# Re-layout of the MLP-phase SBUF tiles: weight-sum buffers, hidden and accumulator tiles, residual rows and the final square scratch

A Trainium2 kernel in raw Bass, reviewed for correctness before it was run.

## The reference

~~~python
import jax, jax.numpy as jnp
from jax import lax
import numpy as np
D_MODEL = 2048
BATCH = 1
SEQ = 256
DEPTH = 1
EPS = 1e-6
Q_BLOCK = 128
NEG = -1e30
MLA_HEADS = 8
MLA_Q_RANK = 512
MLA_KV_RANK = 256
MLA_NOPE = 128
MLA_ROPE = 64
MLA_V = 128
ROPE_THETA = 10000.0
NSA_HEADS = 16
NSA_KV_GROUPS = 2
NSA_HPG = NSA_HEADS // NSA_KV_GROUPS
NSA_DK = 64
NSA_DV = 64
CMP_LEN = 32
CMP_STRIDE = 16
CMP_HIDDEN = 256
SEL_LEN = 64
SEL_TOPK = 16
WINDOW = 512
FORCE_BONUS = 1e4
NSA_KV_WIDTH = NSA_KV_GROUPS * (NSA_DK + NSA_DV)
MIX_WIDTH = MLA_HEADS * MLA_V + NSA_HEADS * NSA_DV
MLP_HIDDEN = 4 * D_MODEL
IN_SIZES = (MLA_Q_RANK, MLA_KV_RANK, MLA_ROPE, NSA_HEADS * NSA_DK,
            NSA_KV_WIDTH, NSA_KV_WIDTH, NSA_KV_WIDTH, 3 * NSA_HEADS)
IN_WIDTH = sum(IN_SIZES)
kernel_name = "hybrid_mla_nsa_block"
def rmsnorm(x, w):
    xf = x.astype(jnp.float32)
    y = xf * lax.rsqrt(jnp.mean(xf * xf, axis=-1, keepdims=True) + EPS)
    return (y * w.astype(jnp.float32)).astype(x.dtype)
def _split_cols(t, sizes):
    offs = np.cumsum(sizes)[:-1].tolist()
    return jnp.split(t, offs, axis=-1)
def rope_cos_sin(positions, dim):
    inv = 1.0 / (ROPE_THETA ** (jnp.arange(0, dim, 2, dtype=jnp.float32) / dim))
    ang = positions.astype(jnp.float32)[..., None] * inv
    return jnp.cos(ang), jnp.sin(ang)
def apply_rope(x, cos, sin):
    xf = x.astype(jnp.float32)
    half = xf.shape[-1] // 2
    x1, x2 = xf[..., :half], xf[..., half:]
    return jnp.concatenate([x1 * cos - x2 * sin, x2 * cos + x1 * sin], axis=-1).astype(x.dtype)
def alibi_slopes(n):
    start = 2.0 ** (-8.0 / n)
    return start ** jnp.arange(1, n + 1, dtype=jnp.float32)
def masked_softmax(s, mask):
    p = jax.nn.softmax(jnp.where(mask, s, NEG), axis=-1)
    return jnp.where(mask, p, 0.0)
def mla_attention(c_q, c_kv, k_rope, positions, q_norm_w, w_uq, kv_norm_w, w_ukv):
    B, T, _ = c_q.shape
    q = (rmsnorm(c_q, q_norm_w) @ w_uq).reshape(B, T, MLA_HEADS, MLA_NOPE + MLA_ROPE)
    q_nope, q_pe = q[..., :MLA_NOPE], q[..., MLA_NOPE:]
    kv = (rmsnorm(c_kv, kv_norm_w) @ w_ukv).reshape(B, T, MLA_HEADS, MLA_NOPE + MLA_V)
    k_nope, v = kv[..., :MLA_NOPE], kv[..., MLA_NOPE:]
    cos, sin = rope_cos_sin(positions, MLA_ROPE)
    q_pe = apply_rope(q_pe, cos[:, :, None], sin[:, :, None])
    k_pe = apply_rope(k_rope, cos, sin)
    scale = (MLA_NOPE + MLA_ROPE) ** -0.5
    nb = T // Q_BLOCK
    qn_b = jnp.moveaxis(q_nope.reshape(B, nb, Q_BLOCK, MLA_HEADS, MLA_NOPE), 1, 0)
    qp_b = jnp.moveaxis(q_pe.reshape(B, nb, Q_BLOCK, MLA_HEADS, MLA_ROPE), 1, 0)
    kpos = jnp.arange(T)
    def block(args):
        i, qn, qp = args
        s = (jnp.einsum('bqhd,bkhd->bhqk', qn, k_nope)
             + jnp.einsum('bqhd,bkd->bhqk', qp, k_pe)).astype(jnp.float32) * scale
        qpos = i * Q_BLOCK + jnp.arange(Q_BLOCK)
        p = masked_softmax(s, kpos[None, :] <= qpos[:, None])
        return jnp.einsum('bhqk,bkhd->bqhd', p.astype(v.dtype), v)
    out = lax.map(block, (jnp.arange(nb), qn_b, qp_b))
    return jnp.moveaxis(out, 0, 1).reshape(B, T, MLA_HEADS * MLA_V)
def nsa_attention(q, kv_cmp, kv_slc, kv_win, gate_logits,
                  cmp_pos_k, cmp_pos_v, cmp_w1_k, cmp_w2_k, cmp_w1_v, cmp_w2_v):
    B, T, _ = q.shape
    G, HG = NSA_KV_GROUPS, NSA_HPG
    q = q.reshape(B, T, G, HG, NSA_DK)
    gates = jax.nn.sigmoid(gate_logits.astype(jnp.float32)).reshape(B, T, G, HG, 3).astype(q.dtype)
    def kv_split(kv):
        kv = kv.reshape(B, T, G, NSA_DK + NSA_DV)
        return kv[..., :NSA_DK], kv[..., NSA_DK:]
    k_c, v_c = kv_split(kv_cmp)
    k_s, v_s = kv_split(kv_slc)
    k_w, v_w = kv_split(kv_win)
    n_cmp = (T - CMP_LEN) // CMP_STRIDE + 1
    cmp_start = jnp.arange(n_cmp) * CMP_STRIDE
    cmp_end = cmp_start + CMP_LEN - 1
    tok_idx = cmp_start[:, None] + jnp.arange(CMP_LEN)[None, :]
    def compress(t, pos, w1, w2):
        blk = t[:, tok_idx] + pos[None, None, :, None, :]
        blk = blk.transpose(0, 1, 3, 2, 4).reshape(B, n_cmp, G, CMP_LEN * t.shape[-1])
        return jax.nn.gelu(blk @ w1) @ w2
    k_cmp = compress(k_c, cmp_pos_k, cmp_w1_k, cmp_w2_k)
    v_cmp = compress(v_c, cmp_pos_v, cmp_w1_v, cmp_w2_v)
    n_sel = T // SEL_LEN
    top_k = min(SEL_TOPK, n_sel)
    sel_start = jnp.arange(n_sel) * SEL_LEN
    overlap = ((cmp_start[:, None] <= sel_start[None, :] + SEL_LEN - 1)
               & (cmp_end[:, None] >= sel_start[None, :])).astype(jnp.float32)
    slopes = alibi_slopes(NSA_HEADS).reshape(G, HG)[None, :, :, None, None]
    k_s_g = k_s.transpose(0, 2, 1, 3)
    v_s_g = v_s.transpose(0, 2, 1, 3)
    k_w_pad = jnp.pad(k_w, ((0, 0), (WINDOW, 0), (0, 0), (0, 0)))
    v_w_pad = jnp.pad(v_w, ((0, 0), (WINDOW, 0), (0, 0), (0, 0)))
    scale = NSA_DK ** -0.5
    gather = jax.vmap(jax.vmap(lambda src, idx: src[idx]))
    blk_ids = jnp.arange(n_sel)
    nb = T // Q_BLOCK
    q_b = jnp.moveaxis(q.reshape(B, nb, Q_BLOCK, G, HG, NSA_DK), 1, 0)
    g_b = jnp.moveaxis(gates.reshape(B, nb, Q_BLOCK, G, HG, 3), 1, 0)
    def block(args):
        i, qb, gb = args
        qpos = i * Q_BLOCK + jnp.arange(Q_BLOCK)
        s = jnp.einsum('bqghd,bngd->bghqn', qb, k_cmp).astype(jnp.float32) * scale
        dist = qpos[:, None] - cmp_end[None, :]
        s = s - slopes * dist.astype(jnp.float32)
        p_c = masked_softmax(s, dist >= 0)
        o_c = jnp.einsum('bghqn,bngd->bqghd', p_c.astype(v_cmp.dtype), v_cmp)
        imp = jnp.einsum('bghqn,ns->bgqs', p_c, overlap)
        cur = qpos // SEL_LEN
        forced = ((blk_ids[None, :] == 0) | (blk_ids[None, :] == cur[:, None])
                  | (blk_ids[None, :] == cur[:, None] - 1)).astype(jnp.float32)
        score = jnp.where(blk_ids[None, :] <= cur[:, None], imp + FORCE_BONUS * forced, NEG)
        top_val, top_idx = lax.top_k(score, top_k)
        tok = (top_idx[..., None] * SEL_LEN + jnp.arange(SEL_LEN)).reshape(B, G, Q_BLOCK, top_k * SEL_LEN)
        blk_ok = jnp.repeat(top_val > NEG * 0.5, SEL_LEN, axis=-1)
        k_sel = gather(k_s_g, tok)
        v_sel = gather(v_s_g, tok)
        s = jnp.einsum('bqghd,bgqmd->bghqm', qb, k_sel).astype(jnp.float32) * scale
        dist = qpos[None, None, :, None] - tok
        s = s - slopes * dist[:, :, None].astype(jnp.float32)
        p_s = masked_softmax(s, ((dist >= 0) & blk_ok)[:, :, None])
        o_s = jnp.einsum('bghqm,bgqmd->bqghd', p_s.astype(v_sel.dtype), v_sel)
        kw = lax.dynamic_slice_in_dim(k_w_pad, i * Q_BLOCK, WINDOW + Q_BLOCK, axis=1)
        vw = lax.dynamic_slice_in_dim(v_w_pad, i * Q_BLOCK, WINDOW + Q_BLOCK, axis=1)
        kpos = i * Q_BLOCK - WINDOW + jnp.arange(WINDOW + Q_BLOCK)
        dist = qpos[:, None] - kpos[None, :]
        mask = (dist >= 0) & (dist < WINDOW) & (kpos[None, :] >= 0)
        s = jnp.einsum('bqghd,bkgd->bghqk', qb, kw).astype(jnp.float32) * scale
        s = s - slopes * dist.astype(jnp.float32)
        p_w = masked_softmax(s, mask)
        o_w = jnp.einsum('bghqk,bkgd->bqghd', p_w.astype(vw.dtype), vw)
        return gb[..., 0:1] * o_c + gb[..., 1:2] * o_s + gb[..., 2:3] * o_w
    out = lax.map(block, (jnp.arange(nb), q_b, g_b))
    return jnp.moveaxis(out, 0, 1).reshape(B, T, NSA_HEADS * NSA_DV)
def setup_inputs(seed: int = 0) -> dict:
    key = jax.random.key(seed)
    ks = jax.random.split(key, 24)
    f32 = jnp.float32
    def w(k, shape, fan_in):
        return jax.random.normal(k, shape, f32) * (fan_in ** -0.5)
    def gain(k, shape):
        return 1.0 + 0.02 * jax.random.normal(k, shape, f32)
    L = DEPTH
    return {
        "x": jax.random.normal(ks[0], (BATCH, SEQ, D_MODEL), f32),
        "positions": jnp.broadcast_to(jnp.arange(SEQ, dtype=jnp.int32), (BATCH, SEQ)),
        "attn_norm_w": gain(ks[1], (L, D_MODEL)),
        "w_in": w(ks[2], (L, D_MODEL, IN_WIDTH), D_MODEL),
        "mla_q_norm_w": gain(ks[3], (L, MLA_Q_RANK)),
        "mla_w_uq": w(ks[4], (L, MLA_Q_RANK, MLA_HEADS * (MLA_NOPE + MLA_ROPE)), MLA_Q_RANK),
        "mla_kv_norm_w": gain(ks[5], (L, MLA_KV_RANK)),
        "mla_w_ukv": w(ks[6], (L, MLA_KV_RANK, MLA_HEADS * (MLA_NOPE + MLA_V)), MLA_KV_RANK),
        "cmp_pos_k": 0.1 * jax.random.normal(ks[7], (L, CMP_LEN, NSA_DK), f32),
        "cmp_pos_v": 0.1 * jax.random.normal(ks[8], (L, CMP_LEN, NSA_DV), f32),
        "cmp_w1_k": w(ks[9], (L, CMP_LEN * NSA_DK, CMP_HIDDEN), CMP_LEN * NSA_DK),
        "cmp_w2_k": w(ks[10], (L, CMP_HIDDEN, NSA_DK), CMP_HIDDEN),
        "cmp_w1_v": w(ks[11], (L, CMP_LEN * NSA_DV, CMP_HIDDEN), CMP_LEN * NSA_DV),
        "cmp_w2_v": w(ks[12], (L, CMP_HIDDEN, NSA_DV), CMP_HIDDEN),
        "mla_out_norm_w": gain(ks[13], (L, MLA_HEADS * MLA_V)),
        "nsa_out_norm_w": gain(ks[14], (L, NSA_HEADS * NSA_DV)),
        "w_o": w(ks[15], (L, MIX_WIDTH, D_MODEL), MIX_WIDTH),
        "mlp_norm_w": gain(ks[16], (L, D_MODEL)),
        "w_up": w(ks[17], (L, D_MODEL, MLP_HIDDEN), D_MODEL),
        "w_down": w(ks[18], (L, MLP_HIDDEN, D_MODEL), MLP_HIDDEN),
        "final_norm_w": gain(ks[19], (D_MODEL,)),
    }
def reference(x, positions, attn_norm_w, w_in, mla_q_norm_w, mla_w_uq, mla_kv_norm_w, mla_w_ukv,
              cmp_pos_k, cmp_pos_v, cmp_w1_k, cmp_w2_k, cmp_w1_v, cmp_w2_v,
              mla_out_norm_w, nsa_out_norm_w, w_o, mlp_norm_w, w_up, w_down, final_norm_w):
    h = x
    for l in range(DEPTH):
        n = rmsnorm(h, attn_norm_w[l])
        proj = n @ w_in[l]
        c_q, c_kv, k_rope, q_nsa, kv_cmp, kv_slc, kv_win, gate_logits = _split_cols(proj, IN_SIZES)
        y_mla = mla_attention(c_q, c_kv, k_rope, positions, mla_q_norm_w[l], mla_w_uq[l],
                              mla_kv_norm_w[l], mla_w_ukv[l])
        y_nsa = nsa_attention(q_nsa, kv_cmp, kv_slc, kv_win, gate_logits,
                              cmp_pos_k[l], cmp_pos_v[l], cmp_w1_k[l], cmp_w2_k[l],
                              cmp_w1_v[l], cmp_w2_v[l])
        y = jnp.concatenate([rmsnorm(y_mla, mla_out_norm_w[l]),
                             rmsnorm(y_nsa, nsa_out_norm_w[l])], axis=-1)
        h = h + y @ w_o[l]
        n = rmsnorm(h, mlp_norm_w[l])
        h = h + jnp.square(jax.nn.relu(n @ w_up[l])) @ w_down[l]
    return rmsnorm(h, final_norm_w)
_drawn_inputs = setup_inputs
def setup_inputs(seed=0):
    import zlib
    import numpy as np
    out = dict(_drawn_inputs(seed))
    spreads = {}
    factors = {'mla_q_norm_w': 5.986,
     'mla_kv_norm_w': 3.747,
     'cmp_pos_k': 8.0,
     'mla_out_norm_w': 5.162,
     'nsa_out_norm_w': 5.519,
     'mlp_norm_w': 3.818,
     'final_norm_w': 2.929}
    for name, (base, spread) in spreads.items():
        noise = np.random.default_rng([zlib.crc32(name.encode()), seed]).standard_normal(out[name].shape)
        drawn = base * np.exp(spread * noise) if base else spread * noise
        out[name] = __import__('jax').numpy.asarray(drawn.astype(out[name].dtype))
    for name, factor in factors.items():
        out[name] = (out[name] * factor).astype(out[name].dtype)
    return out
~~~

## The kernel before

This version passed the check below.

Parts that the change does not touch are left out, as marked.

~~~python
from contextlib import ExitStack
import numpy as np
import concourse.bass as bass
from concourse import mybir
F32 = mybir.dt.float32
F32R = mybir.dt.float32r
I32 = mybir.dt.int32
ALU = mybir.AluOpType
ACT = mybir.ActivationFunctionType
AX = mybir.AxisListType
P = 128
T, D = 256, 2048
TT = T // P
KT = D // P
EPS = 1e-6
QR, KVR, NOPE, ROPE, MH, MV = 512, 256, 128, 64, 8, 128
NH, NG, DK = 16, 2, 64
CMP_LEN, CMP_STRIDE, CMP_HID = 32, 16, 256
NC = (T - CMP_LEN) // CMP_STRIDE + 1
WINDOW, SEL_LEN, SEL_TOPK = 512, 64, 16
assert T // SEL_LEN <= SEL_TOPK and WINDOW >= T
HID = 4 * D
CW = 832
BW = 816
OFF_Q = CW
OFF_B = CW + NH * DK
MLA_SCALE = float(NOPE + ROPE) ** -0.5
NSA_SCALE = float(DK) ** -0.5
HALF = ROPE // 2
SLOPE = [float(np.float32(2.0 ** (-8.0 / NH)) ** (h + 1)) for h in range(NH)]
BIG = 1e30
SEEN = 3 * P
TWO_PI = 2.0 * np.pi
# ... lines 34 to 36 left out
PI_IN = float(np.nextafter(np.float32(np.pi), np.float32(0)))
MAGIC = float(1.5 * 2 ** 23)
PRM = dict(attn=0, mlp=16, c=32, y=38, posk=54, posv=70)
NPRM = 86
C_IN, B_IN, UQ_PE, UQ_NOPE, UKV_K, UKV_V, WO_M, WO_N, MLP0 = 0, 8, 16, 17, 19, 20, 33, 41, 49
CMP = (21, 23, 25, 27)
A_IN = (22, 24, 26, 28, 29, 30, 31, 32)
RAW, SPLIT = 4, 2
G = 8
GC = 16
# ... lines 47 to 50 left out
STEPS = [("mla", h, h, 0) for h in range(MH)]
# ... lines 52 to 54 left out
NMLA = MH
LAG = 4
RING = 6
LASTSTEP = {s[1]: i for i, s in enumerate(STEPS)}
SUM0 = NMLA + 9
PIECES = {NMLA + 4 + 10 * p: p for p in range(4)}
SOFT = {i: n for n, i in enumerate([i for i, s in enumerate(STEPS) if s[0] != "cmp"])}
PLAN = [("hi", (CMP[0] + 1, 0)), ("lo", (CMP[0] + 1, 0)), ("keys", 0), ("hi", (CMP[0] + 1, 1)), ("lo", (CMP[0] + 1, 1)), ("keys", 1),
# ... lines 63 to 73 left out
for _c in A_IN[4:]:
# ... lines 75 to 78 left out
    _s += 2
assert _s == NMLA
PLAN += [("k", "out"), ("s", NMLA)]
_s = NMLA + 1
EARLY = range(NMLA + 1, NMLA + 5)
ASIDE = {6: [("c", 2)], 11: [("c", 3)]}
# ... lines 85 to 88 left out
ORDER = (((0, "hi", 0), (1, "lo", 0), (1, "hi", 1), (2, "lo", 1)), ((0, "hi", 0), (0, "lo", 0), (1, "hi", 1), (2, "lo", 1)))
for _c in range(WO_M, WO_N + 4):
    for _n, _part in enumerate((0, 2, 1, 3) if _c != WO_N + 3 else (0, 1, 2, 3)):
# ... lines 92 to 103 left out
        _s += 0 if spare else 1
assert _s > len(STEPS) + LAG + 2
HALVED = [i[0] for kind, i in PLAN if kind == "hi" and i[1] == 0]
FREED = list(range(CMP[0], A_IN[3]))
TURNS = ((0, 1, 2, 3), (4, 5, 6, 7))
LATE = {WO_N + 5: TURNS[0], MLP0 - 1: TURNS[1]}
def build(nc, a, out):
    with ExitStack() as ctx:
# ... lines 112 to 117 left out
        X_AT = (nc.sbuf_base + 31) // 32 * 32
# ... lines 119 to 122 left out
        YN_AT = Y_AT + 4 * 8 * 2 * T
# ... lines 124 to 126 left out
        KC_AT = YN_AT + 4 * 2 * 6 * T
        assert e <= KC_AT
        kcT, e = seq(KC_AT, ("kcT", [P, 4, T], F32))
        assert e <= W_AT
        h1a, h1b, e = seq(KC_AT, ("h1a", [2 * NC, 2, CMP_HID], F32), ("h1b", [2 * NC, 2, CMP_HID], F32))
        assert e <= W_AT
        sink, kd, e = seq(Y_AT, ("sink", [P, D], F32), ("kd", [P, 8, TT, 2, DK], F32))
        assert e <= YN_AT
        qnL, kh, e = seq(Y_AT, ("qnL", [P, MH, T], F32R), ("kh", [P, MH, T], F32R))
        assert e <= YN_AT
        qs, kpl, e = seq(YN_AT + 4 * 3 * T, ("qs", [P, 4, 2, T], F32R), ("kpl", [P, T], F32R))
        assert e <= KC_AT
        hidT, s_part, e = seq(Y_AT, ("hidT", [P, 8, TT, 2, P], F32R), ("s_part", [P, 4, 4, 2, P], F32R))
        assert e <= W_AT
        s_both, e = seq(Y_AT + 4 * 2 * 8 * T, ("s_both", [P, 4, 4, 2, P], F32))
        s_sum = s_both[:, :, :, 1, :]
        assert e <= W_AT
        high4, low_at = seq(W_AT, ("high4", [P, RAW, 2048], F32R))
        low4, e = seq(low_at, ("low4", [P, RAW, 2048], F32R))
        assert e <= F_AT
        q2b, qfb, cbias, pc, e = seq(
            X_AT, ("q2b", [P, 2, NH // 4, T], F32R), ("qfb", [P, 2, 2, T], F32),
            ("cbias", [P, NH // 2, TT, 2, NC], F32), ("pc", [P, NH // 2, TT, 2, NC], F32))
        assert e <= Y_AT
        vpad, e = seq(e, ("vpad", [P, TT, 2 * NG, 3 * DK], F32))
        assert e <= Y_AT
        pcs, e = seq(e, ("pcs", [P, NH // 2, TT, 3, 32], F32R))
        assert e <= Y_AT
        bias_odd, e = seq(Y_AT + 4 * 15 * 2 * T, ("bias_odd", [P, SEEN], F32))
        assert e <= W_AT
        ident, wcols, ones, r1, r1q, rc, rm, rn, ssq, root_w, A_AT = seq(
            F_AT, ("ident", [P, P], F32), ("wcols", [P, NPRM], F32), ("ones", [P, 1], F32), ("r1", [P, TT], F32),
            ("r1q", [P, TT], F32), ("rc", [P, 4], F32), ("rm", [P, TT], F32), ("rn", [P, TT], F32),
            ("ssq", [P, 16], F32), ("root_w", [P, 4], F32))
        (posf, posi, den, scl, nmax, cden, cmx, cgate, valid, invf, gates, dist, mask, cdist, cdi, kv_sb, k2h, BLK_AT) = seq(
            A_AT, ("posf", [P, TT], F32), ("posi", [P, TT], I32), ("den", [P, 40, 2], F32), ("scl", [P, 40, 2], F32),
            ("nmax", [P, 40, 2], F32), ("cden", [P, NH * TT], F32), ("cmx", [P, NH * TT], F32),
            ("cgate", [P, NH // 2, TT, 2], F32), ("valid", [P, TT], F32), ("invf", [P, HALF], F32),
            ("gates", [P, TT, 3 * NH], F32), ("dist", [P, SEEN], F32), ("mask", [P, SEEN], F32),
            ("cdist", [P, TT, NC], F32), ("cdi", [P, TT, NC], I32), ("kv_sb", [P, TT, BW], F32), ("k2h", [P, 4, T], F32R))
        (probT, sq, sqacc, w2k, w2v, kc2, vcmp, prm, M_AT) = seq(
            BLK_AT, ("probT", [P, 2, 512], F32), ("sq", [P, 2, T], F32),
            ("sqacc", [P, 2, T], F32), ("w2k", [P, 2, 2, DK], F32), ("w2v", [P, 2, DK], F32),
            ("kc2", [P, NG, 2, NC + 1], F32R), ("vcmp", [96, NG, 2 * DK], F32R), ("prm", [NPRM - KT, P], F32))
        probR, _ = seq(BLK_AT, ("probR", [P, 2, 512], F32R))
        blk, e = seq(BLK_AT, ("blk", [P, 2, 16, 64], F32R))
        assert e <= BLK_AT + 4 * (2 * 512 + 4 * T)
        cs, angs, angk, L_AT = seq(M_AT, ("cs", [P, 2, TT * HALF], F32), ("angs", [P, 2, TT * HALF], F32),
                                   ("angk", [P, 2, TT * HALF], F32))
        bias_even, e = seq(M_AT, ("bias_even", [P, SEEN], F32))
        assert e <= L_AT
        k2l, qpe, C_END = seq(L_AT, ("k2l", [P, 4, T], F32R), ("qpe", [P, TT, MH * ROPE], F32))
        q2a, Q2_END = seq(C_END - 4 * TT * MH * ROPE, ("q2a", [P, 2, NH // 4, T], F32R))
        c_sb, e = seq(L_AT, ("c_sb", [P, TT, CW], F32))
        assert e <= C_END
        qpr, v_sb, Q_AT = seq(C_END, ("qpr", [P, TT, MH * ROPE], F32), ("v_sb", [P, TT, MH * MV], F32))
        assert Q2_END <= C_END + 4 * TT * MH * ROPE
        qh, knT, kpT, kpe, R_AT = seq(
            Q_AT, ("qh", [P, MH, T], F32R), ("knT", [P, MH, T], F32), ("kpT", [P, T], F32R), ("kpe", [P, TT, 2 * ROPE], F32))
        knL, e = seq(Q_AT + 4 * MH * T, ("knL", [P, MH, T], F32R))
        rtmp, blkf, e = seq(R_AT, ("rtmp", [P, 2, MH * HALF], F32), ("blkf", [P, 2, 16, 2 * NC], F32))
        assert e <= nc.sbuf_usable_end
        ysb, prob, e = seq(R_AT, ("ysb", [P, 2, T], F32), ("prob", [P, RING, SEEN], F32))
        assert e <= nc.sbuf_usable_end, (e, nc.sbuf_usable_end)
        qfa, _ = seq(R_AT + 4 * 2 * T, ("qfa", [P, 2, T], F32))
        rrow, e = seq(R_AT - 4 * T, ("rrow", [P, T], F32))
        assert e == R_AT
        di, prm0, _ = seq(L_AT, ("di", [P, SEEN], I32), ("prm0", [KT, P], F32))
        x_sb, _ = seq(C_END, ("x_sb", [P, TT, D], F32))
        h_sb, e = seq(Q_AT, ("h_sb", [P, TT, D], F32))
        assert e <= R_AT
        sink2, e = seq(C_END, ("sink2", [P, D], F32))
        assert e <= Q_AT
        hid, acc, T_AT = seq(A_AT, ("hid", [P, 8, T], F32), ("acc", [P, TT, 1024], F32))
        t_low, t_high, e = seq(T_AT, ("t_low", [P, 2, 2048], F32R), ("t_high", [P, 2, 2048], F32R))
        assert e <= Q_AT
        t_sum, e = seq(T_AT, ("t_sum", [P, 2, 2048], F32))
        acc7, e = seq(Q_AT + 4 * TT * D, ("acc7", [P, 7, 512], F32))
        assert e <= nc.sbuf_usable_end
        fw, e = seq(X_AT, ("fw", [P, D], F32))
        assert e <= Y_AT
        ps = ctx.enter_context(nc.psum_tensor("ps", [P, 8, 512], F32))
        flat = ps[:, :, :].rearrange("p b n -> p (b n)")
        def bank(b, n=512, p0=0, p1=P):
            return ps[p0:p1, b, 0:n]
        def pairs(ap):
            return ap.rearrange("p (k t) -> p k t", k=2)
        def sems(*names):
            return [ctx.enter_context(nc.semaphore(n)) for n in names]
        x_in = sems("x_in0", "x_in1", "x_in2", "x_in3")
        x_first, = sems("x_first")
        raw_in = sems(*[f"raw_in{n}" for n in range(RAW)])
        prm0_in, prm_in, cst_in, w2_in, h_in, fw_in, stored = sems("prm0_in", "prm_in", "cst_in", "w2_in", "h_in", "fw_in", "stored")
        hi_done, half_hi, lo_done, w_used, w_half = sems("hi_done", "half_hi", "lo_done", "w_used", "w_half")
        first_done, head_in, head_hi, head_lo = sems("first_done", "head_in", "head_hi", "head_lo")
        next_in, = sems("next_in")
        act_free, dve_free = sems("act_free", "dve_free")
        pool_c, dve_c = sems("pool_c", "dve_c")
        consts, warm, tables, prm_t, wcols_ok = sems("consts", "warm", "tables", "prm_t", "wcols_ok")
        xt_t, xt_hi, xt_lo, ct_t, ct_hi, ct_lo = sems("xt_t", "xt_hi", "xt_lo", "ct_t", "ct_hi", "ct_lo")
        ssq_ok, rs_ok, ang_ok, sin_ok = sems("ssq_ok", "rs_ok", "ang_ok", "sin_ok")
        c_norm, kpe_ok, qpe_out, qpr_ok, qn_out, kn_out, v_out = sems(
            "c_norm", "kpe_ok", "qpe_out", "qpr_ok", "qn_out", "kn_out", "v_out")
        kv_t, kv_out, qp_t, qp_out, blk_f, blk_hi, blk_ok = sems(
            "kv_t", "kv_out", "qp_t", "qp_out", "blk_f", "blk_hi", "blk_ok")
        v_zero, v_pad, half_ok = sems("v_zero", "v_pad", "half_ok")
        vc_hi, vc_ok = sems("vc_hi", "vc_ok")
        half_lo, = sems("half_lo")
        g_low, g_sum, v_rest = sems("g_low", "g_sum", "v_rest")
        qn_lo, kh_ok, kn_lo, kp_lo, qs_hi, qs_lo = sems("qn_lo", "kh_ok", "kn_lo", "kp_lo", "qs_hi", "qs_lo")
        kd_ok, gexp, gate_ok, q_in, q_hi, q_lo, k_hi, rbc_ok, rr_t, rr_ok = sems(
            "kd_ok", "gexp", "gate_ok", "q_in", "q_hi", "q_lo", "k_hi", "rbc_ok", "rr_t", "rr_ok")
        g_sq, g_in, g_th, g_ok, g_t, g_turned, k_t, k_ok = sems(
            "g_sq", "g_in", "g_th", "g_ok", "g_t", "g_turned", "k_t", "k_ok")
        cs_t, cs_in, cs_sub, cs_exp, pc_ok, cb_ok = sems("cs_t", "cs_in", "cs_sub", "cs_exp", "pc_ok", "cb_ok")
        bias_ok, score_t, score_m, exp_ok, prob_ok, pt_t, pt_out, o_t = sems(
            "bias_ok", "score_t", "score_m", "exp_ok", "prob_ok", "pt_t", "pt_out", "o_t")
        y_out, y_sq, y_hi, y_lo, sq_sum, ysum_t, ysum_ok, yr_ok, guessed = sems(
            "y_out", "y_sq", "y_hi", "y_lo", "sq_sum", "ysum_t", "ysum_ok", "yr_ok", "guessed")
        merged, added, weighted, normed0, normed1, fsq, root_ok = sems(
            "merged", "added", "weighted", "normed0", "normed1", "fsq", "root_ok")
        ht_t, ht_hi, ht_lo, hd_hi, hd_lo = sems("ht_t", "ht_hi", "ht_lo", "hd_hi", "hd_lo")
        up_hi, up_lo, dn_hi, dn_lo, sum_ok, sum_hi, sum_lo = sems(
# ... lines 250 to 293 left out
        LOOP0 = MLP0 + 8
        assert raw_slot(LOOP0) == 0 and split_slot(LOOP0) == 0
        def loads(c):
            return sum(len(chunk(k)[0]) for k in range(c % RAW, c + 1, RAW))
# ... lines 298 to 312 left out
        TABLE = [(a[name][0].rearrange("(r p) -> r p", p=P), row, n) for name, row, n in (
# ... lines 314 to 318 left out
        def _(sp):
# ... lines 320 to 324 left out
            for c in range(LOOP0):
# ... lines 326 to 349 left out
                if c == WO_M + 4:
                    sp.wait_ge(y_lo, MH)
                    for t in range(TT):
                        sp.dma_start(h_sb[:, t, :], x_rows[t]).then_inc(h_in, 16)
            def place_free(n):
                if n < RAW:
# ... lines 356 to 362 left out
            for g in range(1, G):
                for i in range(8):
# ... lines 365 to 368 left out
                    if i < 4:
                        place_free(n)
                        dst = raw[:, n % RAW, :].rearrange("p (b n) -> p b n", b=4)
                        for half, into in enumerate((dst[:, 1:3, :], dst[:, 0:4:3, :])):
                            sp.dma_start(into, dn[:, g - 1, 2 * i:2 * i + 2, 512 * half:512 * half + 512]).then_inc(raw_in[n % RAW], 16)
                    else:
                        load_down(n, g - 1, 2 * (i - 4), 1)
# ... lines 376 to 379 left out
            sp.wait_ge(normed0, 1)
            sp.dma_start(o_rows[0][:, 0:1024], h_sb[:, 0, 0:1024]).then_inc(stored, 16)
            sp.wait_ge(normed1, 1)
            sp.dma_start(o_rows[0][:, 1024:D], acc[:, 0, :]).then_inc(stored, 16)
            for q, (done, count) in enumerate(((normed1, 2), (normed0, 2), (normed1, 3))):
                sp.wait_ge(done, count)
                part = (slice(1024, 1280), slice(0, 512), slice(1280, D))[q]
                sp.dma_start(o_rows[1][:, part], h_sb[:, 1, part]).then_inc(stored, 16)
            sp.wait_ge(stored, 16 * 6)
        @block.gpsimd
        def _(pool):
# ... lines 391 to 420 left out
            pool.wait_ge(guessed, 1)
            improve(r1[:, :], ssq[:, 0:2], root_w[:, 0:2])
            pool.tensor_scalar(r1q[:, :], r1[:, :], -NSA_SCALE, None, ALU.mult).then_inc(rs_ok, 1)
            pool.wait_ge(guessed, 2)
            improve(rc[:, :], ssq[:, 2:6], root_w[:, :])
            pool.tensor_copy(root_w[:, :], rc[:, :]).then_inc(rs_ok, 1)
            def rotate(src, dst, heads, t):
# ... lines 428 to 461 left out
            def root_of_sums(part, dst):
                pool.wait_ge(guessed, 3 + part)
                improve(dst, ssq[:, 6 + 2 * part:8 + 2 * part], root_w[:, 0:2])
                pool.tensor_copy(root_w[:, 0:2], dst).then_inc(yr_ok, 1)
            pool.wait_ge(q_lo, 2)
# ... lines 467 to 494 left out
            for t in range(TT):
                pool.wait_ge(fsq, t + 1)
                pool.tensor_tensor(h_sb[:, t, 0:1024], h_sb[:, t, 0:1024], fw[:, 0:1024], ALU.mult).then_inc(weighted, 1)
        def queries(part):
            high = (q2a, q2b)[part // 2][:, :, 2 * (part % 2):2 * (part % 2) + 2, :]
# ... lines 500 to 506 left out
        def _(act):
# ... lines 508 to 537 left out
            for c in range(2, 8):
# ... lines 539 to 541 left out
                if c in (5, 6):
# ... lines 543 to 546 left out
                    if t:
                        act.wait_ge(ssq_ok, t)
                    act.activation(sink[:, :], x_sb[:, t, :], ACT.Square, accum_out=ssq[:, t:t + 1]).then_inc(ssq_ok, 1)
            split_hi(8)
            act.activation(rc[:, 3:4], ones[:, :], ACT.Sin).then_inc(sin_table, 1)
# ... lines 552 to 559 left out
            for t in range(TT):
# ... lines 561 to 563 left out
                for i, (lo, hi) in enumerate(((0, QR), (QR, QR + KVR))):
                    act.wait_ge(ssq_ok, n)
                    n += 1
                    act.activation(sink[:, lo:hi], c_sb[:, t, lo:hi], ACT.Square,
                                   accum_out=ssq[:, 2 + 2 * i + t:3 + 2 * i + t]).then_inc(ssq_ok, 1)
            act.wait_ge(wcols_ok, 2)
            for c in range(11, 18):
# ... lines 571 to 616 left out
            def slot(i):
# ... lines 618 to 620 left out
                if j >= 0 and LASTSTEP[STEPS[j][1]] == j:
# ... lines 622 to 630 left out
                    act.activation(yT[:, u, 0, :], ysb[:, u % 2, :], ACT.Copy,
                                   scale=wcols[:, PRM["y"] + u:PRM["y"] + u + 1]).then_inc(y_hi, 1)
                    act.activation(sq[:, u % 2, :], ysb[:, u % 2, :], ACT.Square).then_inc(y_sq, 1)
                both = {"mla": 1, "slc": 2}.get(STEPS[i - 1][0], 0) if 0 < i <= len(STEPS) else 0
                for n in range(SOFT[i - 1], SOFT[i - 1] + both) if both else ():
                    act.wait_ge(score_m, n + 1)
                    p = prob[:, n % RING, :]
                    act.activation(p[:, 0:P], p[:, 0:P], ACT.Exp, scale=-1.0, bias=nmax[:, n, 0:1], accum_out=den[:, n, 0:1])
                    act.activation(p[:, P:SEEN], p[:, P:SEEN], ACT.Exp, scale=-1.0, bias=nmax[:, n, 1:2],
                                   accum_out=den[:, n, 1:2]).then_inc(exp_ok, 1)
                if i - 1 in PIECES:
                    p = PIECES[i - 1]
# ... lines 643 to 645 left out
            for kind, i in PLAN:
# ... lines 647 to 674 left out
                elif i == "gelu1":
                    act.wait_ge(g_sum, 1)
                    act.activation(h1a[:, :, :], h1c[:, :, :], ACT.Square).then_inc(g_sq, 1)
                elif i == "gelu2":
                    act.wait_ge(g_in, 1)
# ... lines 680 to 682 left out
                elif i == "norm_n":
                    act.wait_ge(ysum_ok, 2)
                    act.activation(rn[:, :], ssq[:, 8:10], ACT.Sqrt).then_inc(root_n, 1)
                elif kind == "c":
                    act.wait_ge(q_in, i + 1)
# ... lines 688 to 695 left out
            for c in range(WO_N + 4, MLP0):
                split_hi(c + 1)
                for k in LATE.get(c, ()):
                    turned_hi(k)
            def weights_hi(n, g, i, c0, done):
                act.wait_ge(raw_in[n % RAW], landed(n))
                if n < RAW:
                    act.wait_ge(w_used, LOOP0 - 1 + n % 2)
                act.activation(high4[:, n % RAW, c0:2048], raw[:, n % RAW, c0:2048], ACT.Copy).then_inc(done, 1)
            def up_weights_hi(g, i):
                weights_hi(up_at(g, i), g, i, 0, up_hi)
# ... lines 707 to 716 left out
            def square_relu(blocks, n, ready, count):
                act.wait_ge(ready, count)
                act.activation(hid[:, blocks, :], hid[:, blocks, :], ACT.Relu).then_inc(hid_ok, 1)
                act.wait_ge(hid_ok, 2 * n - 1)
                act.activation(hid[:, blocks, :], hid[:, blocks, :], ACT.Square).then_inc(hid_ok, 1)
            def first_copy(half):
                act.wait_ge(w_used, MLP0 + 4 + 4 * half)
                b = 4 * half
                act.activation(hid[:, b:b + 4, :], ps[:, b:b + 4, 0:T], ACT.Copy).then_inc(up_half, 1)
            def up_copy(g, i):
                act.wait_ge(w_used, spent(up_at(g, i)))
                act.wait_ge(hd_lo, 4 * (g - 1) + i // 2 + 1)
                act.wait_ge(s_ok, 3 * (4 * (g - 1) + i // 2 + 1))
                act.activation(hid[:, i, :], bank(0, T), ACT.Copy).then_inc(up_half, 1)
            def hidden_hi(g, p):
                act.wait_ge(hid_ok, hidden_blocks(g, p))
                act.wait_ge(w_used, spent(down_at(g, 4 + p)) if g else MLP0)
                act.activation(hidT[:, 2 * p:2 * p + 2, :, 0, :].rearrange("p k t n -> p (k t) n"),
                               hid[:, 2 * p:2 * p + 2, :].rearrange("p k (t n) -> p (k t) n", t=TT), ACT.Copy).then_inc(hd_hi, 1)
            def tile_sums_hi(g, p):
                act.wait_ge(s_ok, 3 * (4 * g + p + 1))
                act.activation(s_part[:, p, :, 0, :], s_sum[:, p, :, :], ACT.Copy).then_inc(s_hi, 1)
            for c in range(MLP0 + 1, LOOP0):
# ... lines 740 to 743 left out
                if c in (MLP0 + 3, MLP0 + 4):
                    t = c - MLP0 - 3
                    act.wait_ge(ssq_ok, 6 + t)
                    act.activation(sink2[:, :], h_sb[:, t, :], ACT.Square, accum_out=ssq[:, 10 + t:11 + t]).then_inc(ssq_ok, 1)
                if c == MLP0 + 5:
                    first_copy(0)
# ... lines 750 to 752 left out
                    hidden_hi(0, 1)
            tile_sums_hi(0, 0)
            tile_sums_hi(0, 1)
            up_weights_hi(1, 0)
            sums_hi(1, 0)
            down_weights_hi(1, 0)
            first_copy(1)
            up_weights_hi(1, 1)
            square_relu(slice(4, 8), 2, first_sum, 2)
            hidden_hi(0, 2)
            for g in range(1, G):
                for i in range(8):
                    if (g, i) == (1, 0):
                        up_copy(1, 0)
                    elif i < 7:
                        up_weights_hi(g, i + 1)
                    elif g < G - 1:
                        up_weights_hi(g + 1, 0)
                    else:
                        down_weights_hi(G, 0)
                    if i == 0 and g == 1:
                        tile_sums_hi(0, 2)
                    if i == 1:
                        hidden_hi(g - 1, 3)
                        tile_sums_hi(g - 1, 3)
                    if i >= 5:
                        hidden_hi(g, i - 5)
                        if g < G - 1:
                            tile_sums_hi(g, i - 5)
                    if (g, i) != (1, 0):
                        up_copy(g, i)
                    if i < 7:
                        down_weights_hi(g, i + 1)
                    elif g < G - 1:
                        down_weights_hi(g + 1, 0)
                    else:
                        down_weights_hi(G, 1)
                    square_relu(slice(i, i + 1), 3 + 8 * (g - 1) + i, up_sum, 8 * (g - 1) + i + 1)
                    if i < 3:
                        sums_hi(g, i + 1)
                    elif i == 7 and g < G - 1:
                        sums_hi(g + 1, 0)
            def square_sum(t, c0, c1, into, n):
                if n:
                    act.wait_ge(fsq, n)
                act.activation(sink2[:, 0:c1 - c0], h_sb[:, t, c0:c1], ACT.Square, accum_out=ssq[:, into:into + 1]).then_inc(fsq, 1)
            down_weights_hi(G, 2)
            hidden_hi(G - 1, 3)
            for j in range(3, 8):
                down_weights_hi(G, j)
            for t in range(TT):
                act.wait_ge(added, t + 1)
                square_sum(t, 0, 1024, 12 + 2 * t, t)
            def square_root(t, last, before):
                act.wait_ge(fsq, before)
                act.wait_ge(rest_ok, t + 1)
                act.activation(rm[:, t:t + 1], ssq[:, last:last + 1], ACT.Sqrt, scale=1.0 / D, bias=ssq[:, 12 + 2 * t:13 + 2 * t])\
                    .then_inc(sqrt_ok, 1)
            act.wait_ge(last_in, 1)
            square_sum(0, 1024, D, 13, 2)
            square_root(0, 13, 3)
            act.wait_ge(root0, 1)
            act.wait_ge(weighted, 1)
            act.activation(h_sb[:, 0, 0:1024], h_sb[:, 0, 0:1024], ACT.Copy, scale=rc[:, 0:1]).then_inc(normed0, 1)
            act.wait_ge(last_in, 2)
            square_sum(1, 1024, 1536, 15, 3)
            act.wait_ge(last_in, 3)
            square_sum(1, 1536, 1792, 10, 4)
            act.wait_ge(last_in, 4)
            square_sum(1, 1792, D, 11, 5)
            square_root(1, 11, 6)
            act.wait_ge(root1, 1)
            act.wait_ge(weighted, 2)
            for q in range(2):
                part = slice(512 * q, 512 * q + 512)
                act.activation(h_sb[:, 1, part], h_sb[:, 1, part], ACT.Copy, scale=rc[:, 1:2]).then_inc(normed0, 1)
            act.wait_ge(normed0, 3)
            act.dma_start(o_rows[1][:, 512:1024], h_sb[:, 1, 512:1024]).then_inc(stored, 16)
        @block.vector
        def _(dve):
            chain = [0]
            def link(ins):
                chain[0] += 1
                ins.then_inc(dve_c, 1)
                dve.wait_ge(dve_c, chain[0])
            def low(dst, src, high, scale=None):
                if scale is None:
                    return dve.tensor_tensor(dst, src, high.bitcast(F32), ALU.subtract)
                return dve.scalar_tensor_tensor(out=dst, in0=src, scalar=scale, in1=high.bitcast(F32), op0=ALU.mult, op1=ALU.subtract)
            def split_lo(c, half=None):
                if half == 0:
# ... lines 844 to 869 left out
            for c in range(2, 8):
# ... lines 871 to 873 left out
                if c == 7:
                    dve.wait_ge(ssq_ok, 2)
                    link(dve.tensor_scalar(ssq[:, 0:2], ssq[:, 0:2], 1.0 / D, EPS, ALU.mult, ALU.add))
                    guess(r1[:, :], ssq[:, 0:2]).then_inc(guessed, 1)
            dve.wait_ge(cst_in, 32)
            link(dve.tensor_copy(posf[:, :], posi[:, :]))
# ... lines 880 to 900 left out
            dve.wait_ge(ssq_ok, 6)
            link(dve.tensor_scalar(ssq[:, 2:4], ssq[:, 2:4], 1.0 / QR, EPS, ALU.mult, ALU.add))
            link(dve.tensor_scalar(ssq[:, 4:6], ssq[:, 4:6], 1.0 / KVR, EPS, ALU.mult, ALU.add))
            guess(rc[:, :], ssq[:, 2:6]).then_inc(guessed, 1)
            for c in range(11, 18):
                split_lo(c)
# ... lines 907 to 953 left out
            STEP_OF = {n: i for i, n in SOFT.items()}
# ... lines 955 to 1027 left out
            def mean_square(part, dst):
                dve.wait_ge(ysum_t, part + 1)
                square = ssq[:, 6 + 2 * part:8 + 2 * part]
                sums = ps[:, 7, 256:258] if part else ps[:, 5, 0:TT]
                dve.tensor_scalar(square, sums, 1.0 / (MH * MV), EPS, ALU.mult, ALU.add).then_inc(ysum_ok, 1)
# ... lines 1033 to 1043 left out
            def add_attention(part, n, t, group, last):
# ... lines 1045 to 1048 left out
                if part:
                    dve.wait_ge(dve_free, 2 * n + t + 1)
                o = h_sb[:, t, 1024 * n:1024 * n + 1024]
                dve.scalar_tensor_tensor(out=o, in0=flat[:, 1024 * t:1024 * t + 1024], scalar=r[:, t:t + 1], in1=o,
                                         op0=ALU.mult, op1=ALU.add).then_inc(dve_free, 1)
# ... lines 1054 to 1146 left out
            def down_weights_lo(g, i):
                n = down_at(g, i)
                c0 = 512 if g < G and i < 4 else 0
                if c0:
                    dve.wait_ge(sum_ok, 3 * (4 * (g - 1) + i + 1))
                dve.wait_ge(dn_hi, 8 * (g - 1) + i + 1)
                low(low4[:, n % RAW, c0:2048], raw[:, n % RAW, c0:2048], high4[:, n % RAW, c0:2048]).then_inc(dn_lo, 1)
            def weight_sums(g, p):
                n, s = down_at(g, p), 4 * (g - 1) + p
# ... lines 1156 to 1171 left out
            def hidden_lo(g, p):
                dve.wait_ge(hd_hi, 4 * g + p + 1)
                high, rest = [hidT[:, 2 * p:2 * p + 2, :, part, :].rearrange("p k t n -> p (k t) n") for part in range(2)]
                low(rest, hid[:, 2 * p:2 * p + 2, :].rearrange("p k (t n) -> p (k t) n", t=TT), high).then_inc(hd_lo, 1)
            def hidden_parts(g, p):
                q = 3 * (4 * g + p)
                hidden_ready(g, p)
                if g < G - 1:
                    dve.wait_ge(w_used, spent(down_at(g, 4 + p)) if g else MLP0)
                    a11, a12 = [hid[:, 2 * p + j, 0:P] for j in range(2)]
                    a21, a22 = [hid[:, 2 * p + j, P:T] for j in range(2)]
                    s1, s2, s3, s4 = [s_sum[:, p, j, :] for j in range(4)]
                    dve.tensor_tensor(s3, a21, a11, ALU.subtract).then_inc(s_ok, 1)
# ... lines 1185 to 1194 left out
            def first_add(half):
                dve.wait_ge(up_half, half + 1)
                b, o = 4 * half, hid[:, 4 * half:4 * half + 4, :]
                dve.tensor_tensor(o, ps[:, b:b + 4, T:2 * T], o, ALU.add).then_inc(first_sum, 1)
            def up_add(g, i):
                dve.wait_ge(up_half, 2 + 8 * (g - 1) + i + 1)
                dve.tensor_tensor(hid[:, i, :], ps[:, 0, T:2 * T], hid[:, i, :], ALU.add).then_inc(up_sum, 1)
            def products_out(g, banks):
                dve.wait_ge(w_used, spent(down_at(g, 3)))
                for b in banks:
                    o = acc7[:, b - 1, :]
                    m = dve.tensor_copy(o, bank(b)) if g == 1 else dve.tensor_tensor(o, bank(b), o, ALU.add)
                    m.then_inc(prod_out, 1)
            def half_add(g):
                for t in range(TT):
                    if t == 0:
                        dve.wait_ge(half_t, g)
                    else:
                        dve.wait_ge(w_used, spent(down_at(g, 7)))
                    o, src = acc[:, t, :], flat[:, 2048 + 1024 * t:3072 + 1024 * t]
                    m = dve.tensor_copy(o, src) if g == 1 else dve.tensor_tensor(o, src, o, ALU.add)
                    m.then_inc(half_out, 1)
# ... lines 1217 to 1226 left out
            dve.wait_ge(ssq_ok, 8)
            link(dve.tensor_scalar(r1q[:, :], ssq[:, 10:12], 1.0 / D, EPS, ALU.mult, ALU.add))
            link(dve.reciprocal(r1[:, :], r1q[:, :]))
            weight_sums(1, 0)
# ... lines 1231 to 1273 left out
            def last_down():
                for t in range(TT):
                    sums_ready(dve, t, 7, LOOP0 + down_at(G, 3))
                    o = h_sb[:, t, 0:1024]
                    dve.scalar_tensor_tensor(out=o, in0=flat[:, 1024 * t:1024 * t + 1024], scalar=r1[:, t:t + 1], in1=o,
                                             op0=ALU.mult, op1=ALU.add).then_inc(added, 1)
            def combine(dst, x, y, op):
                link(dve.tensor_tensor(acc7[:, dst, :], acc7[:, x, :], acc7[:, y, :], op))
            def merge(t, c0, c1, src):
                o = h_sb[:, t, c0:c1]
                dve.scalar_tensor_tensor(out=o, in0=src, scalar=r1[:, t:t + 1], in1=o, op0=ALU.mult, op1=ALU.add).then_inc(merged, 1)
            half_add(G - 1)
# ... lines 1286 to 1292 left out
            for n, q in enumerate((1, 2, 3, 6)):
                merge(n // 2, 512 * (n % 2), 512 * (n % 2) + 512, acc7[:, q, :])
            dve.wait_ge(half_out, 2 * (G - 1))
            for t in range(TT):
# ... lines 1297 to 1301 left out
            for j in range(6, 8):
                down_weights_lo(G, j)
            def last_add(t, c0, c1):
                o = h_sb[:, t, c0:c1]
                b0 = 2048 + 1024 * t - 1024
                dve.scalar_tensor_tensor(out=o, in0=flat[:, b0 + c0:b0 + c1], scalar=r1[:, t:t + 1], in1=o,
                                         op0=ALU.mult, op1=ALU.add).then_inc(last_in, 1)
            def root(t, part, rest, before, done):
                y, w, minus, half = rc[:, t:t + 1], rc[:, 2 + t:3 + t], root_w[:, t:t + 1], root_w[:, 2 + t:3 + t]
                link(dve.tensor_scalar(half, rest, -0.5, None, ALU.mult))
                dve.wait_ge(fsq, before)
                link(dve.scalar_tensor_tensor(out=minus, in0=part, scalar=-0.5 / D, in1=half, op0=ALU.mult, op1=ALU.add))
                dve.wait_ge(sqrt_ok, t + 1)
                link(dve.reciprocal(y, rm[:, t:t + 1]))
                link(dve.scalar_tensor_tensor(out=w, in0=y, scalar=minus, in1=y, op0=ALU.mult, op1=ALU.mult))
                dve.scalar_tensor_tensor(out=y, in0=w, scalar=1.5, in1=y, op0=ALU.add, op1=ALU.mult).then_inc(done, 1)
            def last_norm(t, c0, c1):
                o = h_sb[:, t, c0:c1]
                dve.scalar_tensor_tensor(out=o, in0=o, scalar=rc[:, t:t + 1], in1=fw[:, c0:c1],
# ... lines 1321 to 1324 left out
            dve.wait_ge(last_in, 1)
            dve.tensor_tensor(acc[:, 0, :], h_sb[:, 0, 1024:D], fw[:, 1024:D], ALU.mult).then_inc(weighted0, 1)
            dve.wait_ge(fsq, 2)
            dve.tensor_scalar(ssq[:, 12:13], ssq[:, 12:13], 1.0 / D, EPS, ALU.mult, ALU.add).then_inc(rest_ok, 1)
            dve.wait_ge(rest_ok, 1)
            root(0, ssq[:, 13:14], ssq[:, 12:13], 3, root0)
# ... lines 1331 to 1333 left out
            dve.wait_ge(weighted0, 1)
            dve.tensor_scalar(acc[:, 0, :], acc[:, 0, :], rc[:, 0:1], None, ALU.mult).then_inc(normed1, 1)
            link(dve.tensor_scalar(ssq[:, 14:15], ssq[:, 14:15], 1.0 / D, EPS, ALU.mult, ALU.add))
            dve.wait_ge(last_t, 2)
# ... lines 1338 to 1341 left out
            dve.scalar_tensor_tensor(out=o, in0=bank(0, 256), scalar=r1[:, 1:2], in1=o, op0=ALU.mult, op1=ALU.add).then_inc(last_in, 1)
            dve.wait_ge(fsq, 4)
            link(dve.scalar_tensor_tensor(out=ssq[:, 14:15], in0=ssq[:, 15:16], scalar=1.0 / D, in1=ssq[:, 14:15],
                                          op0=ALU.mult, op1=ALU.add))
            dve.wait_ge(fsq, 5)
            dve.scalar_tensor_tensor(out=ssq[:, 14:15], in0=ssq[:, 10:11], scalar=1.0 / D, in1=ssq[:, 14:15],
                                     op0=ALU.mult, op1=ALU.add).then_inc(rest_ok, 1)
# ... lines 1349 to 1354 left out
        def _(pe):
# ... lines 1356 to 1382 left out
            LOW, HIGH = (0, 1024), (2048, 3072)
# ... lines 1384 to 1529 left out
            SPANS = ((0, 0, P), (P, P, SEEN))
# ... lines 1531 to 1878 left out
_INS = ["x", "positions", "attn_norm_w", "w_in", "mla_q_norm_w", "mla_w_uq", "mla_kv_norm_w", "mla_w_ukv",
        "cmp_pos_k", "cmp_pos_v", "cmp_w1_k", "cmp_w2_k", "cmp_w1_v", "cmp_w2_v", "mla_out_norm_w",
        "nsa_out_norm_w", "w_o", "mlp_norm_w", "w_up", "w_down", "final_norm_w"]
def kernel(**inputs):
# ... lines 1883 to 1887 left out
    for name in _INS + ["inv_freq"]:
        v = freq if name == "inv_freq" else np.ascontiguousarray(inputs[name])
        arrays[f"in_{name}"] = v
        args[name] = nc.dram_tensor(f"in_{name}", v.shape, mybir.dt.from_np(v.dtype), kind="ExternalInput").ap()
    out = nc.dram_tensor("out", (1, T, D), F32, kind="ExternalOutput").ap()
# ... lines 1893 to 1896 left out
~~~

## The change

The MLP phase keeps its working tiles in SBUF that attention has released. The change puts the weight-sum buffers (`t_low`, `t_high`, `t_sum`) first, just above the start of the region, and moves `hid` and `acc` behind them. The residual rows `h_sb` and the product accumulators `acc7` shift up by 128 bytes to make room. The final sums of squares get their own scratch tile, `sink3`, over the weight-sum space that is free by then.

~~~diff
--- before.py
+++ after.py
@@ -192,17 +192,20 @@
         rrow, e = seq(R_AT - 4 * T, ("rrow", [P, T], F32))
         assert e == R_AT
         di, prm0, _ = seq(L_AT, ("di", [P, SEEN], I32), ("prm0", [KT, P], F32))
         x_sb, _ = seq(C_END, ("x_sb", [P, TT, D], F32))
-        h_sb, e = seq(Q_AT, ("h_sb", [P, TT, D], F32))
+        H_AT = Q_AT + P
+        h_sb, e = seq(H_AT, ("h_sb", [P, TT, D], F32))
         assert e <= R_AT
         sink2, e = seq(C_END, ("sink2", [P, D], F32))
         assert e <= Q_AT
-        hid, acc, T_AT = seq(A_AT, ("hid", [P, 8, T], F32), ("acc", [P, TT, 1024], F32))
+        T_AT = A_AT + 3 * P
         t_low, t_high, e = seq(T_AT, ("t_low", [P, 2, 2048], F32R), ("t_high", [P, 2, 2048], F32R))
-        assert e <= Q_AT
         t_sum, e = seq(T_AT, ("t_sum", [P, 2, 2048], F32))
-        acc7, e = seq(Q_AT + 4 * TT * D, ("acc7", [P, 7, 512], F32))
+        sink3, _ = seq(T_AT, ("sink3", [P, 1024], F32))
+        hid, acc, e = seq(T_AT + 4 * 4 * 2048, ("hid", [P, 8, T], F32), ("acc", [P, TT, 1024], F32))
+        assert e <= H_AT
+        acc7, e = seq(H_AT + 4 * TT * D, ("acc7", [P, 7, 512], F32))
         assert e <= nc.sbuf_usable_end
         fw, e = seq(X_AT, ("fw", [P, D], F32))
         assert e <= Y_AT
         ps = ctx.enter_context(nc.psum_tensor("ps", [P, 8, 512], F32))
@@ -794,9 +797,9 @@
                         sums_hi(g + 1, 0)
             def square_sum(t, c0, c1, into, n):
                 if n:
                     act.wait_ge(fsq, n)
-                act.activation(sink2[:, 0:c1 - c0], h_sb[:, t, c0:c1], ACT.Square, accum_out=ssq[:, into:into + 1]).then_inc(fsq, 1)
+                act.activation(sink3[:, 0:c1 - c0], h_sb[:, t, c0:c1], ACT.Square, accum_out=ssq[:, into:into + 1]).then_inc(fsq, 1)
             down_weights_hi(G, 2)
             hidden_hi(G - 1, 3)
             for j in range(3, 8):
                 down_weights_hi(G, j)
~~~

## The check

The check is the build for the chip, then a run in the instruction-level simulator with its race detector on. The run must end, and the outputs must be finite and agree with the reference within bounds. The ways it can end:

A. it passes
B. a data race: two accesses to the same memory (SBUF, PSUM or DRAM) that nothing orders, a PSUM bank conflict among them
C. a semaphore race: a wait that different increments can meet, or an increment or clear that is not ordered with a wait and can change what the wait sees
D. deadlock or hang: instructions wait on each other for ever, whether the build finds the cycle, the simulator stops, or the run times out
E. NaN or inf turns up in an output or on the way
F. wrong values: finite, but they differ from the reference by more than the check allows
G. a read of memory that was never written or still holds another tile's data, or an access out of bounds
H. the build refuses the kernel: no space, an operand or instruction that the hardware rules do not allow, or a check of the builder such as low-precision accumulation
I. the chip stops the program with an error

## The review, before the run

No instruction, wait or count changes except the scratch tile of `square_sum`. The question is which tiles now alias and whether the old waits order them.

**Addresses.** `seq` is not shown. 32-byte rounding per tile is assumed, because the new assert fails with unrounded sizes. Relative to `A_AT`:
- `BLK_AT` 15904, `L_AT` 28960, `C_END` 37152, `Q_AT` 49440, `H_AT` 49568.
- `t_low`/`t_sum` 384–16768, `t_high` 16768–33152.
- `hid` 33152–41344, `acc` 41344–49536. `assert e <= H_AT` holds with 32 bytes left.
- `sink2` 37152–45344.

**Capacity.** `acc7` now ends 128 bytes higher, at about 212.5 KB above the base if the hidden areas are 32 KiB for x, 32 KiB for y and 64 KiB for weights. That fits in 208 KiB with a few hundred bytes spare.

**`h_sb` against `kpT`.** `h_sb` now covers the first 128 bytes of `kpT`. Its loads follow `sp.wait_ge(y_lo, MH)`, by which time all MLA scores are consumed. Safe.

**`t_sum` over attention tiles.** `scl`, `nmax`, `gates`, `mask`, `kv_sb` and `k2h` are now overwritten by the weight sums, first by `weight_sums(1, 0)`. That comes after `dve.wait_ge(ssq_ok, 8)`, when the attention residual is complete. `t_high` is written through `sums_hi`, downstream of those sums. Safe.

**`sink3` over `t_low`.** It is written after `added`, which DVE raises only after the PE has passed the last down products that read `t_low`. Successive writes wait on `fsq`. Safe.

**`acc` and `hid[4:8]` over `sink2`.** `acc` is first written by DVE after `ssq_ok` 8. `first_copy(1)` follows `sums_hi(1, 0)`, which should wait on DVE work issued after `ssq_ok` 8. Safe.

**`hid[0:4]` over `sink2`: the least trusted place.** The squares at `MLP0 + 3` and `MLP0 + 4` still write all of `sink2`:
`act.activation(sink2[:, :], h_sb[:, t, :], ACT.Square, accum_out=ssq[:, 10 + t:11 + t]).then_inc(ssq_ok, 1)`

At `c == MLP0 + 5`, `first_copy(0)` writes `hid[:, 0:4, :]`, bytes 33152–37248. `sink2` starts at 37152, so the last 24 floats of block 3 (96 bytes) are the first 24 of `sink2`.

In the old layout `hid` was at 0–8192 and could not meet `sink2`. `sink2` then shared bytes with `t_high`, which was written only downstream of `ssq_ok` 8.

The only wait in `first_copy(0)` is `act.wait_ge(w_used, MLP0 + 4)`. That proves the PE finished chunk `MLP0 + 3`, whose high split ACT appears to issue before these squares. It says nothing about the square for `t = 1`, which raises `ssq_ok` to 8. No visible ACT wait for `ssq_ok` 8 precedes the copy. A few lines at the top of that loop are hidden, but the old layout gave no reason to put one there.

Both writers are ACT. The Trainium skill's page on the Bass model says same-engine waits are often required because the pipelines are deep. The kernel itself orders ACT scratch rewrites: `act.wait_ge(ssq_ok, 6 + t)` before `sink2`, and `if n: act.wait_ge(fsq, n)` in `square_sum`. Those waits mainly serve write-after-write on the sink, which suggests the detector demands them. The new overlap has none.

**Numerics.** Arithmetic is unchanged. In issue order `hid` is written last, so the values would be correct. If something fails, it should be the race report.

**Doubts.** The detector might accept in-order ACT writes. A hidden wait might cover the pair. Different rounding in `seq` could trip an assert instead.

Chances: A 0.27, B 0.60, C 0.01, D 0.01, E 0.01, F 0.02, G 0.02, H 0.05, I 0.01.

Forecast: B.

## The result

The version failed with a data race.

~~~text
RaceCondition: Single-core race (core 0)
WRITE(hid_146) without proper synchronization with prior op WRITE(sink2_141) which is Activation instruction #352, but this WRITE is only synchronized with Activation instructions through #350.
Prior Instruction I-1652 : ACT Activation wait:S[ssq_ok]>=7 out=[dt.float32@sink2_141_set:[[2048, 128], [1, 2048]], dt.float32@ssq_87_set+11:[[16, 128], [1, 1]]] in=[dt.float32@h_sb_140_set+2048:[[4096, 128], [1, 2048]], 0, 1, 0] func=ActivationFunctionType.Square  update:S[ssq_ok]++1
Current Instruction I-1657 : ACT Activation wait:S[w_used]>=53 out=[dt.float32@hid_146_set:[[2048, 128], [1, 1024]]] in=[dt.float32@ps_set:[[4096, 128], [512, 4], [1, 256]], 0, 1, 0] func=ActivationFunctionType.Copy  update:S[up_half]++1
~~~

## The repair

A later version passed the same check. Against the failing version:

~~~diff
--- before.py
+++ after.py
@@ -190,19 +190,19 @@
         assert e <= nc.sbuf_usable_end, (e, nc.sbuf_usable_end)
         qfa, _ = seq(R_AT + 4 * 2 * T, ("qfa", [P, 2, T], F32))
         rrow, e = seq(R_AT - 4 * T, ("rrow", [P, T], F32))
         assert e == R_AT
         di, prm0, _ = seq(L_AT, ("di", [P, SEEN], I32), ("prm0", [KT, P], F32))
         x_sb, _ = seq(C_END, ("x_sb", [P, TT, D], F32))
         H_AT = Q_AT + P
         h_sb, e = seq(H_AT, ("h_sb", [P, TT, D], F32))
         assert e <= R_AT
-        sink2, e = seq(C_END, ("sink2", [P, D], F32))
+        sink2, e = seq(A_AT + 3 * P + 4 * 3 * 2048, ("sink2", [P, D], F32))
         assert e <= Q_AT
         T_AT = A_AT + 3 * P
         t_low, t_high, e = seq(T_AT, ("t_low", [P, 2, 2048], F32R), ("t_high", [P, 2, 2048], F32R))
         t_sum, e = seq(T_AT, ("t_sum", [P, 2, 2048], F32))
         sink3, _ = seq(T_AT, ("sink3", [P, 1024], F32))
         hid, acc, e = seq(T_AT + 4 * 4 * 2048, ("hid", [P, 8, T], F32), ("acc", [P, TT, 1024], F32))
         assert e <= H_AT
         acc7, e = seq(H_AT + 4 * TT * D, ("acc7", [P, 7, 512], F32))
         assert e <= nc.sbuf_usable_end
~~~

## Why

**The two writes.** The prior instruction in the message is the second residual square. It waits `ssq_ok>=7`, which is `act.wait_ge(ssq_ok, 6 + t)` with t = 1. It reads `h_sb` from element 2048 and puts its accumulator at `ssq` column 11. It is issued in the trip `c == MLP0 + 4` and fills all of `sink2`.

The current instruction waits `w_used>=53`. Since `MLP0` is 49, this is `act.wait_ge(w_used, MLP0 + 4 + 4 * half)` with half = 0. It writes 1024 elements of `hid`, so it is `first_copy(0)`, issued at `c == MLP0 + 5`.

**Why they share bytes.** The body of `seq` is left out. With each tile rounded up to 32 bytes, and offsets counted from `A_AT`, `C_END` is 37152 and `Q_AT` is 49440. Unrounded sizes would put the end of `acc` past `H_AT` and trip `assert e <= H_AT`, and the build got through.

- The changed line places `hid` at 384 + 32768 = 33152.
- `hid[:, 0:4, :]` is 4096 bytes, so it covers 33152–37248.
- `sink2` stayed at `C_END`, 37152–45344.
- The last 96 bytes of the copy are therefore the first 96 bytes of `sink2`.

Before the change `hid` was at 0–8192 and could not meet `sink2`.

**Why nothing orders them.** Completion of the second square is signalled by `ssq_ok` reaching 8. DVE waits for that value, but the message shows no such wait reaching ACT before the copy. The copy waits for `w_used`, which reports PE progress. The message says ACT is synchronized with its own instructions only through #350, while the square is #352. Issue order on ACT did not satisfy this detector.

**The repair.** One line does the work: `sink2, e = seq(A_AT + 3 * P + 4 * 3 * 2048, ("sink2", [P, D], F32))`. The new start is 384 + 24576 = 24960 and the end is 33152, exactly where `hid` begins. `sink2` now shares no byte with `hid` or `acc`. That removes the conflict itself and does not merely hide it from the checker.

The tile now covers exactly the second slot of `t_high` (24960–33152), together with attention tiles in that range. In the version before the change `sink2` also lay inside `t_high` (then 32768–49152). The wait that kept it safe is therefore probably the same: `dve.wait_ge(ssq_ok, 8)` stands before `weight_sums(1, 0)`, and `t_high` should be written only downstream of those sums. The body of `sums_hi` is left out, so that chain cannot be quoted. The repaired version passed with this overlap in place.

Everything else in the failing change survives the repair unaltered: `H_AT`, the new `T_AT`, `sink3`, and the moves of `hid`, `acc`, `h_sb` and `acc7`. Those lines need no change. The fault was leaving `sink2` where it was while `hid` moved onto it.

**Not settled.** An `act.wait_ge(ssq_ok, 8)` before `first_copy(0)` should also order this pair (not run). The failing run names one conflict. It does not show whether the overlaps of `sink2` with `hid[4:8]` and `acc` in that version were ordered. Which instruction #350 is cannot be counted out, because lines at the top of that loop are left out.

## On a chip

Nothing shown settles it. The Trainium skill's TensorE and PSUM pages call the ScalarE queue strict FIFO, and by the code the shared bytes are the first 24 of the square's 2048 elements and the last 24 of the copy's 1024, so the square's writes there would very likely land first and `hid` would be right. That is an inference: no page measures write-after-write on ScalarE.

## The review in hindsight

The review forecast the right case and named the exact pair of instructions. Two steps decided it. The first was computing addresses after the move: `hid[0:4]` ends at 37248 and `sink2` starts at 37152, a 96-byte overlap that the old layout did not have. The second was asking what the copy's only visible wait proves: it "says nothing about the square for `t = 1`, which raises `ssq_ok` to 8."

It also met the objection that both writers are ACT from the kernel's own code. Existing waits such as `if n: act.wait_ge(fsq, n)` order ACT scratch rewrites, so the detector could be expected to demand one here. The tool message confirmed this through the line "only synchronized with Activation instructions through #350."

One flaw is small. It marked `hid[4:8]` over `sink2` as "Safe" on the word that `sums_hi(1, 0)` "should wait" on later DVE work, and that body is left out. The run neither confirms nor refutes that line. The repair removed that overlap as well.

## What to carry to other kernels

When a change moves tiles placed at hand-computed addresses, recompute the byte range of every tile in the region, including those whose own line did not change. For each new overlap, find a wait in the second writer's stream that proves the first tile's earlier writes and reads have completed. Two writes by one engine in program order were not accepted by the race detector, and a semaphore about another engine's progress did not stand in for the missing one.
